# A change to a kernel

A Trainium2 kernel in Tile. Each change is traced through the code before it is run; then its result is given, and at the end why.

## The inputs

From the reference program:

~~~python
D_MODEL = 1024
BATCH = 1
SEQ = 2048
DEPTH = 1
EPS = 1e-6
ML_HEADS = 4
ML_QK = 64
ML_V = 128
ML_CONV = 4
ML_CHUNK = 64
MLA_HEADS = 8
MLA_NOPE = 64
MLA_ROPE = 32
MLA_V = 64
MLA_Q_RANK = 256
MLA_KV_RANK = 128
ROPE_THETA = 10000.0
Q_BLOCK = 128
D_FF = 4 * D_MODEL
ML_WIDTH = ML_HEADS * ML_V
MLA_WIDTH = MLA_HEADS * MLA_V
MIX_WIDTH = ML_WIDTH + MLA_WIDTH
QK_COLS = 2 * ML_HEADS * ML_QK
GATE_COLS = 2 * ML_HEADS
IN_WIDTH = QK_COLS + 2 * ML_WIDTH + GATE_COLS + MLA_Q_RANK + MLA_KV_RANK + MLA_ROPE
kernel_name = 'hybrid_mlstm_mla_sandwich'
_drawn_inputs = setup_inputs
def setup_inputs(seed: int = 0) -> dict:
    key = jax.random.key(seed)
    ks = jax.random.split(key, 20)
    def nrm(k, shape, scale):
        return jax.random.normal(k, shape, jnp.float32) * scale
    def gain(k, shape):
        return 1.0 + 0.05 * jax.random.normal(k, shape, jnp.float32)
    x = nrm(ks[0], (BATCH, SEQ, D_MODEL), 1.0)
    positions = jnp.broadcast_to(jnp.arange(SEQ, dtype=jnp.int32), (BATCH, SEQ))
    b_gates = jnp.concatenate([nrm(ks[3], (DEPTH, ML_HEADS), 0.1),
                               3.0 + nrm(ks[4], (DEPTH, ML_HEADS), 0.1)], axis=-1)
    return {
        'x': x,
        'positions': positions,
        'norm_pre_mix': gain(ks[1], (DEPTH, D_MODEL)),
        'w_in': nrm(ks[2], (DEPTH, D_MODEL, IN_WIDTH), D_MODEL ** -0.5),
        'b_gates': b_gates,
        'conv_w': nrm(ks[5], (DEPTH, ML_CONV, QK_COLS), ML_CONV ** -0.5),
        'conv_b': nrm(ks[6], (DEPTH, QK_COLS), 0.02),
        'ml_head_norm': gain(ks[7], (DEPTH, ML_WIDTH)),
        'q_norm': gain(ks[8], (DEPTH, MLA_Q_RANK)),
        'w_uq': nrm(ks[9], (DEPTH, MLA_Q_RANK, MLA_HEADS * (MLA_NOPE + MLA_ROPE)), MLA_Q_RANK ** -0.5),
        'kv_norm': gain(ks[10], (DEPTH, MLA_KV_RANK)),
        'w_ukv': nrm(ks[11], (DEPTH, MLA_KV_RANK, MLA_HEADS * (MLA_NOPE + MLA_V)), MLA_KV_RANK ** -0.5),
        'w_out': nrm(ks[12], (DEPTH, MIX_WIDTH, D_MODEL), MIX_WIDTH ** -0.5),
        'norm_post_mix': gain(ks[13], (DEPTH, D_MODEL)),
        'norm_pre_mlp': gain(ks[14], (DEPTH, D_MODEL)),
        'w_up': nrm(ks[15], (DEPTH, D_MODEL, D_FF), D_MODEL ** -0.5),
        'w_down': nrm(ks[16], (DEPTH, D_FF, D_MODEL), D_FF ** -0.5),
        'norm_post_mlp': gain(ks[17], (DEPTH, D_MODEL)),
    }
def setup_inputs(seed=0):
    import zlib
    import numpy as np
    out = dict(_drawn_inputs(seed))
    spreads = {}
    factors = {'conv_b': 22.158, 'q_norm': 8.0, 'kv_norm': 4.139, 'ml_head_norm': 8.0}
    for name, (base, spread) in spreads.items():
        noise = np.random.default_rng([zlib.crc32(name.encode()), seed]).standard_normal(out[name].shape)
        drawn = base * np.exp(spread * noise) if base else spread * noise
        out[name] = jnp.asarray(drawn.astype(out[name].dtype))
    for name, factor in factors.items():
        out[name] = (out[name] * factor).astype(out[name].dtype)
    return out
~~~

## The kernel

This version passes the check below. Parts that the changes do not touch are left out, as marked.

~~~python
import math
from contextlib import ExitStack
import numpy as np
import concourse.bass as bass
import concourse.tile as tile
from concourse import mybir
from concourse._compat import with_exitstack
F32 = mybir.dt.float32
F32R = mybir.dt.float32r
I32 = mybir.dt.int32
AF = mybir.ActivationFunctionType
ALU = mybir.AluOpType
AX = mybir.AxisListType
P = 128
SEQ = 2048
DM = 1024
KD = DM // P
TB = 512
NB = SEQ // TB
NT = SEQ // P
EPS = 1e-6
DFF = 4096
NH = 8
QSCALE2 = 96.0
NEG = -3.0e38
XDB = 3
C_CONVW, C_CONVB, C_GPRE, C_HN, C_QN, C_KVN, C_N = 0, 16, 20, 28, 32, 34, 35
K_ID, K_MASK, K_MASKT, K_INV, K_OFF, K_N = 0, 128, 640, 768, 769, 770
R_BG, R_POST, R_PRE, R_POSTM, R_N = 0, 8, 8 + DM, 8 + 2 * DM, 8 + 3 * DM
INV_FREQ_BITS = [
# ... lines 31 to 36 left out
ROUND_MAGIC = float(1.5 * 2**23)
def f32(ap):
    return ap.bitcast(F32)
@with_exitstack
def trunk(ctx: ExitStack, tc: tile.TileContext, x, xT, pos, wu, uqw, ukw, uvw, wout, wup, wdn, cols, rows, consts, out, dbg=None):
    nc = tc.nc
    PSUM = bass.MemoryType.PSUM
    DRAM = bass.MemoryType.DRAM
    vec, act, pool, pe = nc.vector, nc.scalar, nc.gpsimd, nc.tensor
    dma = nc.sync.dma_start
    def mm3(o, ah, al, bh, bl, start, stop):
        pe.matmul(o, ah, bh, start=start, stop=False)
        pe.matmul(o, ah, bl, start=False, stop=False)
        pe.matmul(o, al, bh, start=False, stop=stop)
    def sb(stack, name, bufs, side="left"):
        return stack.enter_context(tc.tile_pool(name=name, bufs=bufs, side=side, reuse_waits="tile"))
    def pp(stack, name, bufs, side="left"):
        return stack.enter_context(tc.tile_pool(name=name, bufs=bufs, side=side, space=PSUM, reuse_waits="tile"))
    top = ctx.enter_context(tc.tile_pool(name="top", bufs=1))
    dram = ctx.enter_context(tc.tile_pool(name="dram", bufs=1, space=DRAM))
    cst = top.tile([P, K_N], F32, tag="cst", name="cst")
    col = top.tile([P, C_N], F32, tag="col", name="col")
# ... lines 59 to 61 left out
    ones = top.tile([P, P], F32, tag="ones", name="ones")
    zeros = top.tile([16, P], F32, tag="zeros", name="zeros")
    mhalf = top.tile([P, 8], F32, tag="mhalf", name="mhalf")
    hT = dram.tile([DM, SEQ], F32, tag="hT", name="hT")
    krd = dram.tile([64, SEQ], F32, tag="krd", name="krd")
    trigd = dram.tile([64, SEQ], F32, tag="trigd", name="trigd")
    cd = dram.tile([3 * P, SEQ], F32, tag="cd", name="cd")
    sumd = dram.tile([NH, SEQ], F32, tag="sumd", name="sumd")
    recd = dram.tile([NH, SEQ], F32, tag="recd", name="recd")
    x1d = dram.tile([SEQ, DM], F32, tag="x1d", name="x1d")
    x1Td = dram.tile([DM, SEQ // 2], F32, tag="x1Td", name="x1Td")
    phr = ExitStack()
    b1 = sb(phr, "b1", 1, "right")
    b2 = sb(phr, "b2", 2, "right")
    ps1 = pp(phr, "ps1", 1, "right")
    ph = ExitStack()
    xp = sb(ph, "xp", 1)
    ld = sb(ph, "ld", 3)
    wp = sb(ph, "wp", 5)
    e2 = sb(ph, "e2", 2)
    psm = pp(ph, "psm", 2)
    dma(col, cols)
    def wload(b, u):
        wr = ld.tile([P, 1024], F32, tag="wr", name=f"wr{b}_{u}")
        dma(wr, wu[u])
        return wr
    def wsplit(b, u, wr):
        h = wp.tile([P, 1024], F32R, tag="wh", name=f"wh{b}_{u}")
        l = wp.tile([P, 1024], F32R, tag="wl", name=f"wl{b}_{u}")
        for e in range(2 if b == 0 and u == 0 else 1):
            s = slice(e * 512, e * 512 + 512) if b == 0 and u == 0 else slice(0, 1024)
            act.copy(h[:, s], wr[:, s])
            vec.tensor_tensor(l[:, s], wr[:, s], f32(h[:, s]), ALU.subtract)
        return h, l
    def xsplit(b):
        xh, xl = [], []
        for k in range(KD):
            xr = ld.tile([P, TB], F32, tag="xr", name=f"xr{b}_{k}")
            dma(xr, xT[k * P : (k + 1) * P, b * TB : (b + 1) * TB])
            bufs = 2 if k < XDB else 1
            h = xp.tile([P, TB], F32R, tag=f"xh{k}", name=f"xh{b}_{k}", bufs=bufs)
            l = xp.tile([P, TB], F32R, tag=f"xl{k}", name=f"xl{b}_{k}", bufs=bufs)
            g = col[:, C_GPRE + k : C_GPRE + k + 1]
            act.activation(h, xr, AF.Copy, scale=g)
            vec.scalar_tensor_tensor(l, xr, g, f32(h), ALU.mult, ALU.subtract)
            xh.append(h)
            xl.append(l)
        return xh, xl
    first = wload(0, 0)
    xs = xsplit(0)
    dma(cst, consts)
    vec.memset(ones, 1.0)
    vec.memset(zeros, 0.0)
    vec.memset(mhalf, -0.5)
    bg = b1.tile([P, 8], F32, tag="bg", name="bg")
    dma(bg, rows[:, R_BG : R_BG + 8].broadcast_to((P, 8)))
    halo = b1.tile([P, 4, 3], F32, tag="halo", name="halo")
    vec.memset(halo, 0.0)
    mrow = b1.tile([1, 20], F32, tag="mrow", name="mrow")
    vec.memset(mrow[:, 16:20], 0.0)
    cst8 = [b1.tile([P, 2, 129], F32, tag=f"C{p}", name=f"C{p}") for p in range(2)]
    for p in range(2):
        pool.memset(cst8[p], 0.0)
    vext = b1.tile([P, 4, 4, 129], F32, tag="vext", name="vext")
    pool.memset(vext[:, :, :, 128:129], 1.0)
    qbd = b1.tile([P, 2, 2, TB], F32, tag="qbd", name="qbd")
    pool.memset(qbd[0:64, :, 1], 0.0)
    pool.memset(qbd[64:128, :, 0], 0.0)
    def bcast_stat(ss, n, mul, add, nm):
        ms = e2.tile([P, n], F32, tag=f"ms{n}", name=f"ms{nm}")
        vec.tensor_scalar(ms, ss, mul, add, ALU.mult, ALU.add)
        rs = e2.tile([P, n], F32, tag=f"rs{n}", name=f"rs{nm}")
        pool.tensor_tensor(rs, ms, mhalf[:, :n], ALU.pow)
        pt = ps1.tile([P, 512], F32, tag="tr", name=f"pt{nm}")
        pe.transpose(pt[:n, :P], rs, ident)
        rr = e2.tile([n, P], F32, tag=f"rr{n}", name=f"rr{nm}")
        vec.tensor_copy(rr, pt[:n, :P])
        dd = dram.tile([1, n * P], F32, tag=f"dd{nm}", name=f"dd{nm}")
        dma(dd.rearrange("o (n p) -> (o n) p", p=P), rr)
        return rs, dd
    def xstats(b):
        ss = e2.tile([P, 4], F32, tag="ssx", name=f"ssx{b}")
        for t in range(4):
            xt = ld.tile([P, DM], F32, tag="wr", name=f"xt{b}_{t}")
            dma(xt, x[(b * 4 + t) * P : (b * 4 + t + 1) * P, :])
            act.activation(xt, xt, AF.Square, accum_out=ss[:, t : t + 1])
        rs, dd = bcast_stat(ss, 4, 1.0 / DM, EPS, f"x{b}")
        bc = e2.tile([P, TB], F32, tag="rsbc", name=f"rsbc{b}")
        dma(bc, dd.broadcast_to((P, TB)))
        return rs, bc
    def rope_tables():
        inv = cst[:, K_INV : K_INV + 1]
        off = cst[:, K_OFF : K_OFF + 1]
        off2 = b1.tile([P, 1], F32, tag="off2", name="off2")
        vec.tensor_scalar(off2, off, 2 * math.pi, None, ALU.mult)
        for q in range(2):
            pi = e2.tile([P, 512], I32, tag="raw", name=f"pi{q}")
            ang = e2.tile([P, 512], F32, tag="cy", name=f"ang{q}")
            kk = e2.tile([P, 512], F32, tag="cth", name=f"kk{q}")
# ... lines 161 to 177 left out
    for b in range(NB):
        rs_x, rs_bc = st_x[b]
        t0 = b * TB
        xh, xl = xs
        def mtile(u, wr=None):
            h, l = wsplit(b, u, wr if wr is not None else wload(b, u))
            ps = psm.tile([P, TB], F32, tag="mm", name=f"mm{b}_{u}")
            for k in range(KD):
                s = slice(k * P, (k + 1) * P)
                mm3(ps, h[:, s], l[:, s], xh[k], xl[k], k == 0, k == KD - 1)
            return ps
        ps = mtile(0, first if b == 0 else None)
        G = e2.tile([P, TB], F32, tag="G", name=f"G{b}", bufs=1)
        vec.tensor_tensor(G, ps, rs_bc, ALU.mult)
        dma(krd[:, t0 : t0 + TB], G[64:128, :])
        gp = ps1.tile([P, 512], F32, tag="tr", name=f"gp{b}")
        for c in range(4):
            pe.transpose(gp[:, c * 8 : c * 8 + 8], G[0:8, c * P : (c + 1) * P], ident[0:8, 0:8])
        gt = b2.tile([P, 4, 8], F32, tag="gt", name=f"gt{b}")
        vec.tensor_tensor(gt, gp[:, 0:32].rearrange("p (c e) -> p c e", e=8), bg.rearrange("p (o e) -> p o e", o=1).broadcast_to((P, 4, 8)), ALU.add)
        st = b2.tile([P, 2, 4, 4], F32, tag="st", name=f"st{b}")
        vec.tensor_copy(st[:, 0], gt[:, :, 0:4])
        fg = gt[:, :, 4:8]
        sm = b2.tile([P, 6, 4, 4], F32, tag="sm", name=f"sm{b}")
        a_, T_, z_, z2, p_, mf = (sm[:, i] for i in range(6))
        vec.scalar_tensor_tensor(a_, fg, -1.0, fg, ALU.mult, ALU.max)
        act.activation(T_, a_, AF.Tanh, scale=0.5)
        vec.tensor_scalar(z_, T_, 3.0, None, ALU.add)
# ... lines 206 to 214 left out
        rp_ = ps1.tile([P, 512], F32, tag="tr", name=f"rp{b}")
        for i in range(2):
            pe.transpose(rp_[0:16, i * P : (i + 1) * P], st[:, i].rearrange("p c h -> p (c h)"), ident)
        R = b2.tile([16, 9, P], F32, tag="R", name=f"R{b}", bufs=1)
# ... lines 219 to 224 left out
        bea = b2.tile([16, 2], F32, tag="bea", name=f"bea{b}")
        vec.tensor_copy(bea[:, 0:1], rb[:, 127:128])
        vec.tensor_tensor(bea[:, 1:2], rb[:, 127:128], rcm[:, 127:128], ALU.add)
        tp = ps1.tile([P, 512], F32, tag="tr", name=f"tp{b}")
        for i in range(2):
            pe.transpose(tp[0:1, i * 16 : i * 16 + 16], bea[:, i : i + 1], ident[0:16, 0:16])
        rw1 = b2.tile([1, 5, 4, 4], F32, tag="rw1", name=f"rw1{b}")
# ... lines 232 to 241 left out
        tp2 = ps1.tile([P, 512], F32, tag="tr", name=f"tp2{b}")
# ... lines 243 to 245 left out
        mc = b2.tile([16, 2], F32, tag="mc", name=f"mc{b}")
        vec.tensor_copy(mc, tp2[0:16, 0:2])
        sp = b2.tile([P, 4, 2], F32, tag="sp", name=f"sp{b}")
# ... lines 249 to 255 left out
        act.activation(rem, rm, AF.Exp, scale=-1.0)
        act.activation(rkw, ru, AF.Exp, bias=mc[:, 1:2])
        wd = dram.tile([2, 16, P], F32, tag=f"wd{b}", name=f"wd{b}")
        dma(wd[0], rw)
        dma(wd[1], riw)
        tp3 = ps1.tile([P, 512], F32, tag="tr", name=f"tp3{b}")
        for i, r in enumerate((ru, rem, rkw)):
            pe.transpose(tp3[:, i * 16 : i * 16 + 16], r, ident[0:16, 0:16])
        tm = b2.tile([P, 3, 4, 4], F32, tag="tm", name=f"tm{b}")
        vec.tensor_copy(tm, tp3[:, 0:48].rearrange("p (a c h) -> p a c h", a=3, c=4))
        kT = b2.tile([P, 2, TB], F32, tag="kT", name=f"kT{b}", bufs=1)
        for t in range(4):
            ps = mtile(1 + t)
            raw = e2.tile([P, TB + 3], F32, tag="raw", name=f"raw{b}_{t}")
# ... lines 270 to 272 left out
            y = e2.tile([P, TB], F32, tag="cy", name=f"cy{b}_{t}")
            th = e2.tile([P, TB], F32, tag="cth", name=f"cth{b}_{t}")
# ... lines 275 to 286 left out
        for c in range(4):
            ps = psm.tile([P, TB], F32, tag="mm", name=f"mv{b}_{c}")
            s = slice(c * P, (c + 1) * P)
            for k in range(KD):
                h, l = vu[k // 2]
                m = slice((k % 2) * 512, (k % 2) * 512 + 512)
                mm3(ps, xh[k][:, s], xl[k][:, s], h[:, m], l[:, m], k == 0, k == KD - 1)
            act.activation(vext[:, c, :, 0:128], ps.rearrange("p (h e) -> p h e", h=4), AF.Copy, scale=rs_x[:, c : c + 1])
        if b + 1 < NB:
            st_x[b + 1] = xstats(b + 1)
        gate = b2.tile([P, 4, TB], F32, tag="gate", name=f"gate{b}", bufs=1)
        for h in range(4):
            ps = mtile(9 + h)
            vec.tensor_tensor(gate[:, h], ps, rs_bc, ALU.mult)
            act.activation(gate[:, h], gate[:, h], AF.Tanh, scale=0.5)
            vec.tensor_scalar(gate[:, h], gate[:, h], 1.0, col[:, C_HN + h : C_HN + h + 1], ALU.add, ALU.mult)
        ssp = ps1.tile([P, 512], F32, tag="tr", name=f"ssp{b}")
        cc = e2.tile([P, 3, TB], F32, tag="cc", name=f"cc{b}", bufs=1)
        for i in range(3):
            ps = mtile(13 + i)
            vec.tensor_tensor(cc[:, i], ps, rs_bc, ALU.mult)
            sq = e2.tile([P, TB], F32, tag="cth", name=f"sq{b}_{i}")
            act.activation(sq, cc[:, i], AF.Square)
            for c in range(4):
                pe.matmul(ssp[:, i * 4 + c : i * 4 + c + 1], sq[:, c * P : (c + 1) * P], ones[:, 0:1], start=True, stop=True)
        ssc = e2.tile([P, 12], F32, tag="ssc", name=f"ssc{b}")
        vec.tensor_copy(ssc, ssp[:, 0:12])
        ss8 = e2.tile([P, 8], F32, tag="ss8", name=f"ss8{b}")
        vec.tensor_tensor(ss8[:, 0:4], ssc[:, 0:4], ssc[:, 4:8], ALU.add)
        vec.tensor_scalar(ss8[:, 0:4], ss8[:, 0:4], QSCALE2 / 256, QSCALE2 * EPS, ALU.mult, ALU.add)
        vec.tensor_scalar(ss8[:, 4:8], ssc[:, 8:12], 1.0 / 128, EPS, ALU.mult, ALU.add)
        _, dd = bcast_stat(ss8, 8, 1.0, 0.0, f"c{b}")
        cbc = e2.tile([P, 2, TB], F32, tag="cbc", name=f"cbc{b}", bufs=1)
        dma(cbc.rearrange("p a t -> p (a t)"), dd.broadcast_to((P, 2 * TB)))
        for i in range(3):
            pool.tensor_tensor(cc[:, i], cc[:, i], cbc[:, i // 2], ALU.mult)
        dma(cd[:, t0 : t0 + TB].rearrange("(i p) t -> p i t", p=P), cc)
        if b + 1 < NB:
            xs = xsplit(b + 1)
        if b == 0:
            rope_tables()
        if b == NB - 1:
            ph.close()
        for c in range(4):
            cs = slice(c * P, (c + 1) * P)
            sps = ps1.tile([P, 4, P], F32, tag="S", name=f"S{b}_{c}", bufs=2)
            for p in range(2):
                pe.matmul(sps[:, 2 * p : 2 * p + 2], kT[:, p, cs], qbd[:, p, :, cs], start=True, stop=True)
            E = b2.tile([P, 4, P], F32, tag="E", name=f"E{b}_{c}")
            dma(
# ... lines 337 to 339 left out
            iwbc = b2.tile([P, 2, P], F32, tag="iwbc", name=f"iwbc{b}_{c}")
# ... lines 341 to 349 left out
            qs = b2.tile([P, 2, P], F32, tag="qs", name=f"qs{b}_{c}")
# ... lines 351 to 353 left out
            num = ps1.tile([P, 2, 512], F32, tag="num", name=f"num{b}_{c}")
# ... lines 355 to 358 left out
            kt = ps1.tile([P, 2, P], F32, tag="kv", name=f"kt{b}_{c}")
            for p in range(2):
                pe.transpose(kt[:, p], kT[:, p, cs], ident)
            kw = b2.tile([P, 2, 2, 64], F32, tag="kw", name=f"kw{b}_{c}")
# ... lines 363 to 366 left out
            for p in range(2):
                kv = ps1.tile([P, 2, 129], F32, tag="kv", name=f"kv{b}_{c}_{p}")
                pe.matmul(kv, kw[:, p], vext[:, c, 2 * p : 2 * p + 2], start=True, stop=True)
                for hh in range(2):
                    s = slice(hh * 64, hh * 64 + 64)
                    vec.scalar_tensor_tensor(cst8[p][s, hh], cst8[p][s, hh], sp[s, c, p : p + 1], kv[s, hh], ALU.mult, ALU.add)
            numv = num[:, :, 0:258].rearrange("p q (e d) -> p q e d", e=2)
            sm2 = b2.tile([P, 5, 2, 2], F32, tag="sm2", name=f"sm2{b}_{c}")
            dp, d2, ssn, t2, rr = (sm2[:, i] for i in range(5))
            vec.tensor_tensor(dp, numv[:, :, :, 128], tm[:, 1, c].rearrange("p (q e) -> p q e", q=2), ALU.max)
            vec.scalar_tensor_tensor(dp, numv[:, :, :, 128], -1.0, dp, ALU.mult, ALU.max)
            jk = b2.tile([P, P], F32, tag="jk", name=f"jk{b}_{c}")
            for h in range(4):
                act.activation(jk, numv[:, h // 2, h % 2, 0:128], AF.Square, accum_out=ssn[:, h // 2, h % 2 : h % 2 + 1])
            vec.tensor_tensor(d2, dp, dp, ALU.mult)
            vec.tensor_scalar(d2, d2, 4 * EPS, None, ALU.mult)
            vec.scalar_tensor_tensor(t2, ssn, 4.0 / 128, d2, ALU.mult, ALU.add)
            pool.tensor_tensor(rr.rearrange("p q e -> p (q e)"), t2.rearrange("p q e -> p (q e)"), mhalf[:, 0:4], ALU.pow)
            hn = b2.tile([P, 2, 2, P], F32, tag="hn", name=f"hn{b}_{c}")
            for q in range(2):
                vec.tensor_tensor(hn[:, q], numv[:, q, :, 0:128], rr[:, q].rearrange("p (e o) -> p e o", o=1).broadcast_to((P, 2, P)), ALU.mult)
            ht = ps1.tile([P, 4, P], F32, tag="S", name=f"ht{b}_{c}", bufs=2)
            for h in range(4):
                pe.transpose(ht[:, h], hn[:, h // 2, h % 2], ident)
            ho = b2.tile([P, 4, P], F32, tag="ho", name=f"ho{b}_{c}")
            vec.tensor_tensor(ho, ht, gate[:, :, cs], ALU.mult)
            dma(hT[0:512, t0 + c * P : t0 + (c + 1) * P].rearrange("(h p) t -> p h t", p=P), ho)
    pa = ExitStack()
    pc = ExitStack()
    av = sb(pa, "av", 1)
    pq = pp(pa, "pq", 1)
    pm = pp(pa, "pm", 1)
    a1 = sb(pc, "a1", 1)
    a2 = sb(pc, "a2", 2)
    trig = a1.tile([P, SEQ], F32, tag="trig", name="trig")
    pool.memset(trig[0:64, :], 1.0)
    dma(trig[64:128, :], trigd)
    def split(nm, src, shape, pl, tag):
        raw = a2.tile(shape, F32, tag="tq", name=f"{nm}r")
        dma(raw, src)
        h = pl.tile(shape, F32R, tag=f"{tag}h", name=f"{nm}h")
        l = pl.tile(shape, F32R, tag=f"{tag}l", name=f"{nm}l")
        act.copy(h, raw)
        vec.tensor_tensor(l, raw, f32(h), ALU.subtract)
        return h, l
    Qh, Ql, Kh, Kl = [], [], [], []
    krt = []
    def qkset(s, pl):
        for lst, n, v in ((Qh, "Qh", None), (Ql, "Ql", 0.0), (Kh, "Kh", 1.0), (Kl, "Kl", 0.0)):
            t = pl.tile([97, SEQ], F32R, tag=f"{n}{s}", name=f"{n}{s}")
            if v is not None:
                pool.memset(f32(t[96:97, :]), v)
            lst.append(t)
    ch, cl = {}, {}
    ukh, ukl = split("uk", ukw, [P, 512], a1, "uk")
    qkset(0, av)
    for b in range(NB):
        bs = slice(b * TB, (b + 1) * TB)
        for i in (2, 0, 1):
            raw = a2.tile([P, TB], F32, tag="tr", name=f"craw{b}_{i}")
            dma(raw, cd[i * P : (i + 1) * P, b * TB : (b + 1) * TB])
            h = a1.tile([P, TB], F32R, tag=f"ch{i}_{b}", name=f"ch{i}_{b}")
            l = a1.tile([P, TB], F32R, tag=f"cl{i}_{b}", name=f"cl{i}_{b}")
            g = col[:, C_QN + i : C_QN + i + 1]
            act.activation(h, raw, AF.Copy, scale=g)
            vec.scalar_tensor_tensor(l, raw, g, f32(h), ALU.mult, ALU.subtract)
            ch[i, b], cl[i, b] = h, l
        G = a2.tile([P, TB], F32, tag="tq", name=f"kG{b}")
        dma(G[64:128, :], krd[:, bs])
        t1 = a2.tile([P, TB], F32, tag="tr", name=f"kt1{b}")
        vec.tensor_tensor(t1[64:96], G[64:96], trig[64:96, bs], ALU.mult)
        vec.tensor_tensor(G[64:96], G[96:128], trig[96:128, bs], ALU.mult)
        pool.tensor_tensor(t1[64:96], t1[64:96], G[64:96], ALU.add)
        act.copy(Kh[0][64:96, bs], t1[64:96])
        vec.tensor_tensor(Kl[0][64:96, bs], t1[64:96], f32(Kh[0][64:96, bs]), ALU.subtract)
    uvh, uvl = split("uv", uvw, [P, 512], a1, "uv")
    Vh = av.tile([P, NT, 4, 66], F32R, tag="Vh", name="Vh")
    Vl = av.tile([P, NT, 4, 66], F32R, tag="Vl", name="Vl")
    pool.memset(f32(Vh[:, :, :, 64:66]), 1.0)
    pool.memset(f32(Vl[:, :, :, 64:66]), 0.0)
    def vpair(g, t):
        m = slice(g * 256, g * 256 + 256)
        ps = pq.tile([P, 2, 256], F32, tag="q", name=f"v{g}_{t}")
        for d in range(2):
            b, o = (t + d) // 4, ((t + d) % 4) * P
            mm3(ps[:, d], ch[2, b][:, o : o + P], cl[2, b][:, o : o + P], uvh[:, m], uvl[:, m], True, True)
        pv = ps.rearrange("p d (h e) -> p d h e", h=4)
        act.copy(Vh[:, t : t + 2, :, 0:64], pv)
        vec.tensor_tensor(Vl[:, t : t + 2, :, 0:64], pv, f32(Vh[:, t : t + 2, :, 0:64]), ALU.subtract)
    uq = {}
    def prep_q(h, b):
        s = h % 2
        if b == 0:
            uq[h] = split(f"uq{h}", uqw[h], [P, 256], a2, "uq")
        uh, ul = uq[h]
        bs = slice(b * TB, (b + 1) * TB)
        ps = pq.tile([P, TB], F32, tag="q", name=f"qq{h}_{b}")
        for k in range(2):
            mm3(ps, uh[:, k * P : (k + 1) * P], ul[:, k * P : (k + 1) * P], ch[k, b], cl[k, b], k == 0, k == 1)
        tq = a2.tile([P, TB], F32, tag="tq", name=f"tq{h}_{b}")
        tr = a2.tile([P, TB], F32, tag="tr", name=f"tr{h}_{b}")
        vec.tensor_tensor(tq[0:96], ps[0:96], trig[0:96, bs], ALU.mult)
        vec.tensor_tensor(tr[64:96], ps[96:128], trig[96:128, bs], ALU.mult)
        pool.tensor_tensor(tq[64:96], tq[64:96], tr[64:96], ALU.add)
        act.copy(Qh[s][0:96, bs], tq[0:96])
        vec.tensor_tensor(Ql[s][0:96, bs], tq[0:96], f32(Qh[s][0:96, bs]), ALU.subtract)
    def prep_k(h, b):
        s = h % 2
        bs = slice(b * TB, (b + 1) * TB)
        ps = pq.tile([P, TB], F32, tag="q", name=f"kk{h}_{b}")
        m = slice(h * 64, h * 64 + 64)
        mm3(ps[0:64], ukh[:, m], ukl[:, m], ch[2, b], cl[2, b], True, True)
        act.copy(Kh[s][0:64, bs], ps[0:64])
        vec.tensor_tensor(Kl[s][0:64, bs], ps[0:64], f32(Kh[s][0:64, bs]), ALU.subtract)
    mps = {}
    mpools = [pm]
    def max_piece(h, qb, j, kb):
        s = h % 2
        if (j, kb) == (0, 0):
            mps[h, qb] = a2.tile([P, 4, 4], F32, tag="mp", name=f"mp{h}_{qb}")
        mp = mps[h, qb]
        q0 = qb * TB + j * P
        n = TB if kb < qb else (j + 1) * P
        ps = mpools[(j + kb) % len(mpools)].tile([P, TB], F32, tag="m", name=f"m{h}_{qb}_{j}_{kb}")
        pe.matmul(ps[:, :n], Qh[s][0:96, q0 : q0 + P], Kh[s][0:96, kb * TB : kb * TB + n], start=True, stop=True)
        if kb < qb:
            vec.tensor_reduce(mp[:, j, kb : kb + 1], ps, axis=AX.X, op=ALU.max)
        else:
            jk = a2.tile([P, TB], F32, tag="jk", name=f"jk{h}_{qb}_{j}", bufs=1)
            vec.tensor_tensor_reduce(
                out=jk[:, :n], in0=ps[:, :n], in1=maskneg[:, 512 - n :], op0=ALU.add, op1=ALU.max, scale=1.0, scalar=NEG,
                accum_out=mp[:, j, kb : kb + 1],
            )
    def max_end(h, qb):
        s = h % 2
        mx = a2.tile([P, 4], F32, tag="mx", name=f"mx{h}_{qb}")
        vec.tensor_reduce(mx, mps[h, qb][:, :, 0 : qb + 1], axis=AX.X, op=ALU.max)
        pt = pq.tile([P, TB], F32, tag="q", name=f"mt{h}_{qb}")
        pe.transpose(pt[0:4, 0:P], mx, ident)
        mr = a2.tile([4, P], F32, tag="mr", name=f"mr{h}_{qb}")
        vec.tensor_copy(mr, pt[0:4, 0:P])
        mw = a2.tile([97, TB], F32, tag="mw", name=f"mw{h}_{qb}", bufs=1)
        for j in range(4):
            dma(mw[96:97, j * P : (j + 1) * P], mr[j : j + 1, :])
        act.activation(Qh[s][96:97, qb * TB : (qb + 1) * TB], mw[96:97], AF.Copy, scale=-1.0)
    def fillers(h):
        f = []
        for b in range(NB):
            f.append(lambda b=b: prep_k(h, b))
            f.append(lambda b=b: prep_q(h, b))
        for qb in range(NB):
            for j in range(4):
                for kb in range(qb + 1):
                    f.append(lambda qb=qb, j=j, kb=kb: max_piece(h, qb, j, kb))
            f.append(lambda qb=qb: max_end(h, qb))
        return f
    f0 = fillers(0)
    for f in f0[:8]:
        f()
    for t in range(0, NT, 2):
        vpair(0, t)
    for f in f0[8:]:
        f()
    phr.close()
    pr = ExitStack()
    ar = sb(pr, "ar", 1, "right")
    ar2 = sb(pr, "ar2", 2, "right")
    pm2 = pp(pr, "pm2", 1, "right")
    pS = pp(pr, "pS", 3, "right")
    po = pp(pr, "po", 2, "right")
    mpools.append(pm2)
    qkset(1, ar)
    for b in range(NB):
        bs = slice(b * TB, (b + 1) * TB)
        act.copy(Kh[1][64:96, bs], f32(Kh[0][64:96, bs]))
        act.copy(Kl[1][64:96, bs], f32(Kl[0][64:96, bs]))
    def attend(h, qb, fill):
        s, hv = h % 2, h % 4
        o = po.tile([P, TB], F32, tag="o", name=f"o{h}_{qb}")
        last = 4 * qb + 3
        late = []
        def step(kt):
            j = max(0, kt - 4 * qb)
            n = TB - j * P
            q0, k0 = qb * TB + j * P, kt * P
            S = pS.tile([P, TB], F32, tag="S", name=f"S{h}_{qb}_{kt}")
            qs, ks = slice(q0, q0 + n), slice(k0, k0 + P)
            mm3(S[:, :n], Kh[s][:, ks], Kl[s][:, ks], Qh[s][:, qs], Ql[s][:, qs], True, True)
            if kt >= 4 * qb:
                vec.tensor_tensor(S[:, 0:P], S[:, 0:P], maskT, ALU.add)
            p = ar2.tile([P, TB], F32, tag="p", name=f"p{h}_{qb}_{kt}")
            hi = ar2.tile([P, TB], F32R, tag="ph", name=f"ph{h}_{qb}_{kt}", bufs=4)
            lo = ar2.tile([P, TB], F32R, tag="pl", name=f"pl{h}_{qb}_{kt}", bufs=4)
            act.activation(hi[:, :n], S[:, :n], AF.Exp)
            act.activation(p[:, :n], S[:, :n], AF.Exp)
            (pool if kt % 4 == 3 else vec).tensor_tensor(lo[:, :n], p[:, :n], f32(hi[:, :n]), ALU.subtract)
            def pv():
                oo = o[0:66, j * P :]
                pe.matmul(oo, Vh[:, kt, hv, :], hi[:, :n], start=(kt == 0), stop=False)
                pe.matmul(oo, Vl[:, kt, hv, :], hi[:, :n], start=False, stop=False)
                pe.matmul(oo, Vh[:, kt, hv, :], lo[:, :n], start=False, stop=(kt == last))
            return pv
        def end():
            ot = ar2.tile([65, TB], F32, tag="ot", name=f"ot{h}_{qb}")
            act.copy(ot, o[0:65])
            bs = slice(qb * TB, (qb + 1) * TB)
            dma(hT[512 + h * 64 : 576 + h * 64, bs], ot[0:64])
            dma(sumd[h : h + 1, bs], ot[64:65])
        for kt in range(last + 1):
            yield step(kt), (end if kt == last else None)
    LAG = 2
    late = []
    def drain(n):
        while len(late) > n:
            pv, end = late.pop(0)
            pv()
            if end is not None:
                end()
    for h in range(NH):
        fill = fillers(h + 1) if h + 1 < NH else []
        if h == 4:
            fill = [lambda t=t: vpair(1, t) for t in range(4, NT, 2)] + fill
        total, done, n = len(fill), 0, 0
        for qb in range(NB):
            for item in attend(h, qb, fill):
                late.append(item)
                n += 1
                want = min(total, -(-total * n // 38))
                while done < want:
                    fill[done]()
                    done += 1
                drain(LAG)
        if h == 3:
            drain(0)
            for t in range(0, 4, 2):
                vpair(1, t)
        if h == NH - 1:
            drain(0)
        if h >= 1 or h == NH - 1:
            for g in ([h - 1] if h < NH - 1 else [h - 1, h]):
                sm = ar2.tile([P, 16], F32, tag="rsm", name=f"rsm{g}")
                dma(sm, sumd[g].rearrange("(p e) -> p e", e=16))
                vec.reciprocal(sm, sm)
                dma(recd[g].rearrange("(p e) -> p e", e=16), sm)
# ... lines 611 to 613 left out
    if dbg == "p2":
        for i in range(4):
            nc.sync.dma_start(out[i * 512 : (i + 1) * 512].rearrange("r d -> (r d)"), hT[i * 256 : (i + 1) * 256].rearrange("r d -> (r d)"))
        nc.sync.dma_start(out[0:16].rearrange("r d -> (r d)"), recd.rearrange("r d -> (r d)"))
        return
    HB = SEQ // 2
    FC = 2
    NF = DFF // P
    mlp = sb(ctx, "mlp", 1)
    x1h = [[mlp.tile([P, TB], F32R, tag=f"x1h{k}_{s}", name=f"x1h{k}_{s}") for s in range(2)] for k in range(KD)]
    x1l = [[mlp.tile([P, TB], F32R, tag=f"x1l{k}_{s}", name=f"x1l{k}_{s}") for s in range(2)] for k in range(KD)]
    ss2 = mlp.tile([P, NT], F32, tag="ss2", name="ss2")
    gcol = mlp.tile([P, KD], F32, tag="gcol", name="gcol")
    nc.sync.dma_start(gcol, rows[:, R_PRE : R_PRE + DM].rearrange("o (k p) -> p (o k)", p=P))
    with ExitStack() as ph:
# ... lines 629 to 632 left out
        gpost = o1.tile([P, DM], F32, tag="gpost", name="gpost")
        nc.sync.dma_start(gpost, rows[:, R_POST : R_POST + DM].broadcast_to((P, DM)))
        woh, wol = [], []
        def load_wo(k):
            raw = o2.tile([P, DM], F32, tag="wor", name=f"wor{k}")
            nc.sync.dma_start(raw, wout[k * P : (k + 1) * P, :])
            h = o1.tile([P, DM], F32R, tag=f"woh{k}", name=f"woh{k}")
            l = o1.tile([P, DM], F32R, tag=f"wol{k}", name=f"wol{k}")
            act.copy(h, raw)
            vec.tensor_tensor(l, raw, f32(h), ALU.subtract)
            woh.append(h)
            wol.append(l)
        GT = 2
        for blk in range(NB):
            x1s = []
            for gi in range(4 // GT):
# ... lines 649 to 651 left out
                pss = [pmm.tile([P, 2, 512], F32, tag="mm", name=f"op{t0}_{t}") for t in range(GT)]
                for k in range(KD):
                    if blk == 0 and gi == 0:
                        load_wo(k)
                    raw = o2.tile([P, n], F32, tag="hr", name=f"hr{t0}_{k}")
                    nc.sync.dma_start(raw, hT[k * P : (k + 1) * P, t0 : t0 + n])
                    if k >= 4:
                        rb = o2.tile([P, n], F32, tag="rb", name=f"rb{t0}_{k}")
# ... lines 660 to 663 left out
                    h = o1.tile([P, n], F32R, tag=f"hh{k}", name=f"hh{t0}_{k}")
                    l = o1.tile([P, n], F32R, tag=f"hl{k}", name=f"hl{t0}_{k}")
# ... lines 666 to 672 left out
                for t in range(GT):
                    ti = t0 // P + t
                    ps = pss[t].rearrange("p c d -> p (c d)")
                    sm = o2.tile([P, 4], F32, tag="osm", name=f"osm{ti}")
                    y1 = o2.tile([P, DM], F32, tag="y1", name=f"y1{ti}", bufs=1)
# ... lines 678 to 680 left out
                    xt = o2.tile([P, DM], F32, tag="xt", name=f"xt{ti}")
                    nc.sync.dma_start(xt, x[ti * P : (ti + 1) * P, :])
                    x1 = o1.tile([P, DM], F32, tag=f"x1{ti % 5}", name=f"x1{ti}")
# ... lines 684 to 688 left out
            for k in range(KD):
                pt = ptr.tile([P, 4, P], F32, tag="t", name=f"xtr{blk}_{k}")
# ... lines 691 to 697 left out
                else:
                    xg = o2.tile([P, TB], F32, tag="xg", name=f"xg{blk}_{k}")
# ... lines 700 to 705 left out
    with ExitStack() as ph:
# ... lines 707 to 711 left out
        gpm = m1.tile([P, DM], F32, tag="gpm", name="gpm")
        nc.sync.dma_start(gpm, rows[:, R_POSTM : R_POSTM + DM].broadcast_to((P, DM)))
        v2 = m1.tile([P, NT], F32, tag="v2", name="v2")
        vec.tensor_scalar(v2, ss2, 1.0 / DM, EPS, ALU.mult, ALU.add)
        vec.reciprocal(v2, v2)
        y = m1.tile([P, HB // P, DM], F32, tag="y", name="y")
        def weight(nm, src, tag, bufs):
            raw = m2.tile([P, DM], F32, tag="wr", name=f"{nm}r")
            nc.sync.dma_start(raw, src)
            h = m2.tile([P, DM], F32R, tag=f"{tag}h", name=f"{nm}h", bufs=bufs)
            l = m2.tile([P, DM], F32R, tag=f"{tag}l", name=f"{nm}l", bufs=bufs)
            act.copy(h, raw)
            vec.tensor_tensor(l, raw, f32(h), ALU.subtract)
            return h, l
        def up(hb, f):
            uh, ul = weight(f"u{hb}_{f}", wup[f], "u", 2)
            hh = m3.tile([P, HB], F32R, tag="hh", name=f"hh{hb}_{f}")
            hl = m3.tile([P, HB], F32R, tag="hl", name=f"hl{hb}_{f}")
            for s in range(2):
                ps = pu.tile([P, TB], F32, tag="u", name=f"pu{hb}_{f}_{s}")
# ... lines 732 to 734 left out
                r = m2.tile([P, TB], F32, tag="r", name=f"r{hb}_{f}_{s}")
# ... lines 736 to 741 left out
        def finish(hb, t):
            ti = hb * 8 + t
            sm = m2.tile([P, 4], F32, tag="fsm", name=f"fsm{ti}")
            jk = m2.tile([P, DM], F32, tag="wr", name=f"fj{ti}")
# ... lines 746 to 751 left out
            xt = m2.tile([P, DM], F32, tag="wr", name=f"fx{ti}")
# ... lines 753 to 756 left out
        for hb in range(2):
            if hb == 1:
                for k in range(KD):
                    for s in range(2):
                        raw = m2.tile([P, TB], F32, tag="r", name=f"xr{k}_{s}")
                        nc.sync.dma_start(raw, x1Td[k * P : (k + 1) * P, s * TB : (s + 1) * TB])
                        h = mlp.tile([P, TB], F32R, tag=f"x1h{k}_{s}", name=f"x1h{k}_{s}b")
                        l = mlp.tile([P, TB], F32R, tag=f"x1l{k}_{s}", name=f"x1l{k}_{s}b")
# ... lines 765 to 768 left out
            for c in range(NF // FC):
# ... lines 770 to 776 left out
                for t in range(HB // P):
                    ts = slice(t * P, (t + 1) * P)
                    for e in range(2):
                        m = slice(e * 512, e * 512 + 512)
                        ps = pd.tile([P, 512], F32, tag="d", name=f"pd{hb}_{c}_{t}_{e}")
# ... lines 782 to 793 left out
    def unit(c):
        return c.reshape(KD, P, P).transpose(1, 0, 2).reshape(P, KD * P)
# ... lines 796 to 810 left out
    uvw = np.ascontiguousarray(ukv[:, :, 64:].reshape(P, 512))
    wup = np.ascontiguousarray(a["w_up"][0].reshape(KD, P, DFF // P, P).transpose(2, 1, 0, 3).reshape(DFF // P, P, DM))
    def cv(v):
        return v.reshape(-1, P).T
# ... lines 815 to 842 left out
def build(arrays, dbg=None):
    import concourse.bacc as bacc
    nc = bacc.Bacc("TRN2", target_bir_lowering=False, num_devices=1)
    args = [
        nc.dram_tensor(f"in_{n}_dram", v.shape, mybir.dt.from_np(v.dtype), kind="ExternalInput").ap() for n, v in arrays.items()
    ]
    out = nc.dram_tensor("out_0_dram", (SEQ, DM), F32, kind="ExternalOutput").ap()
    with tile.TileContext(nc) as tc:
        trunk(tc, *args, out, dbg=dbg)
    return nc
def kernel(**inputs):
    from concourse.bass_utils import run_bass_kernel_spmd
    arrays = prepare(inputs)
    nc = build(arrays)
    r = run_bass_kernel_spmd(nc, [{f"in_{n}_dram": v for n, v in arrays.items()}], core_ids=[0])
    return r.results[0]["out_0_dram"].reshape(1, SEQ, DM)
~~~

## The check

Each version is built for the chip and then run in the instruction-level simulator with its race detector on. The run must end, and the outputs must be finite and agree with the reference within bounds. A version can fail by a data race, a semaphore race, a deadlock, NaN or inf, wrong values, a read of memory that it has not written, or a refusal by the build. The simulator fills memory that was never written with NaN and refuses most reads of bytes that still belong to an earlier tile. Tile gives a tile its slot at its first write; tiles of one tag take their slots in the order in which the code first writes them, while other ready work may be reordered; a deadlock over slots is found when the kernel is built. The race detector takes semaphore waits and drains, with what follows from them, as order. Queue order serves between TensorE's matmuls and transposes, except in the row-tile case below; on another engine it does not order a compute instruction's write after an earlier compute instruction's read, whatever the distance. It also counts as data races, when nothing orders them, two engines on one PSUM bank and 32-partition quadrant, reads included; two matmuls from different row tiles of one tiling mode into one bank and quadrant; and two Pool instructions in which different Q7 cores both read or both write the same 16 partitions, the cores being counted from each operand's start partition. A wait on an engine's compute instruction covers its earlier compute instructions. Most reads of SBUF or PSUM bytes last written under another tensor's name are refused, padding included.

## Change 1, to the kernel above

~~~diff
--- before.py
+++ after.py
@@ -63,9 +63,9 @@
     zeros = top.tile([16, P], F32, tag="zeros", name="zeros")
     mhalf = top.tile([P, 8], F32, tag="mhalf", name="mhalf")
     hT = dram.tile([DM, SEQ], F32, tag="hT", name="hT")
-    krd = dram.tile([64, SEQ], F32, tag="krd", name="krd")
+    krds = [dram.tile([64, TB], F32, tag=f"krd{b}", name=f"krd{b}") for b in range(NB)]
     trigd = dram.tile([64, SEQ], F32, tag="trigd", name="trigd")
-    cd = dram.tile([3 * P, SEQ], F32, tag="cd", name="cd")
+    cds = [dram.tile([3 * P, TB], F32, tag=f"cd{b}", name=f"cd{b}") for b in range(NB)]
     sumd = dram.tile([NH, SEQ], F32, tag="sumd", name="sumd")
     recd = dram.tile([NH, SEQ], F32, tag="recd", name="recd")
     x1d = dram.tile([SEQ, DM], F32, tag="x1d", name="x1d")
@@ -88,8 +88,8 @@
     def wsplit(b, u, wr):
         h = wp.tile([P, 1024], F32R, tag="wh", name=f"wh{b}_{u}")
         l = wp.tile([P, 1024], F32R, tag="wl", name=f"wl{b}_{u}")
-        for e in range(2 if b == 0 and u == 0 else 1):
-            s = slice(e * 512, e * 512 + 512) if b == 0 and u == 0 else slice(0, 1024)
+        for e in range(2 if b == 0 and u == 13 else 1):
+            s = slice(e * 512, e * 512 + 512) if b == 0 and u == 13 else slice(0, 1024)
             act.copy(h[:, s], wr[:, s])
             vec.tensor_tensor(l[:, s], wr[:, s], f32(h[:, s]), ALU.subtract)
         return h, l
@@ -107,7 +107,7 @@
             xh.append(h)
             xl.append(l)
         return xh, xl
-    first = wload(0, 0)
+    first = wload(0, 13)
     xs = xsplit(0)
     dma(cst, consts)
     vec.memset(ones, 1.0)
@@ -186,10 +186,31 @@
                 s = slice(k * P, (k + 1) * P)
                 mm3(ps, h[:, s], l[:, s], xh[k], xl[k], k == 0, k == KD - 1)
             return ps
-        ps = mtile(0, first if b == 0 else None)
+        ssp = ps1.tile([P, 512], F32, tag="tr", name=f"ssp{b}")
+        cc = e2.tile([P, 3, TB], F32, tag="cc", name=f"cc{b}", bufs=1)
+        for i in range(3):
+            ps = mtile(13 + i, first if b == 0 and i == 0 else None)
+            vec.tensor_tensor(cc[:, i], ps, rs_bc, ALU.mult)
+            sq = e2.tile([P, TB], F32, tag="cth", name=f"sq{b}_{i}")
+            act.activation(sq, cc[:, i], AF.Square)
+            for c in range(4):
+                pe.matmul(ssp[:, i * 4 + c : i * 4 + c + 1], sq[:, c * P : (c + 1) * P], ones[:, 0:1], start=True, stop=True)
+        ssc = e2.tile([P, 12], F32, tag="ssc", name=f"ssc{b}")
+        vec.tensor_copy(ssc, ssp[:, 0:12])
+        ss8 = e2.tile([P, 8], F32, tag="ss8", name=f"ss8{b}")
+        vec.tensor_tensor(ss8[:, 0:4], ssc[:, 0:4], ssc[:, 4:8], ALU.add)
+        vec.tensor_scalar(ss8[:, 0:4], ss8[:, 0:4], QSCALE2 / 256, QSCALE2 * EPS, ALU.mult, ALU.add)
+        vec.tensor_scalar(ss8[:, 4:8], ssc[:, 8:12], 1.0 / 128, EPS, ALU.mult, ALU.add)
+        _, dd = bcast_stat(ss8, 8, 1.0, 0.0, f"c{b}")
+        cbc = e2.tile([P, 2, TB], F32, tag="cbc", name=f"cbc{b}", bufs=1)
+        dma(cbc.rearrange("p a t -> p (a t)"), dd.broadcast_to((P, 2 * TB)))
+        for i in range(3):
+            vec.scalar_tensor_tensor(cc[:, i], cc[:, i], col[:, C_QN + i : C_QN + i + 1], cbc[:, i // 2], ALU.mult, ALU.mult)
+        dma(cds[b].rearrange("(i p) t -> p i t", p=P), cc)
+        ps = mtile(0)
         G = e2.tile([P, TB], F32, tag="G", name=f"G{b}", bufs=1)
         vec.tensor_tensor(G, ps, rs_bc, ALU.mult)
-        dma(krd[:, t0 : t0 + TB], G[64:128, :])
+        dma(krds[b], G[64:128, :])
         gp = ps1.tile([P, 512], F32, tag="tr", name=f"gp{b}")
         for c in range(4):
             pe.transpose(gp[:, c * 8 : c * 8 + 8], G[0:8, c * P : (c + 1) * P], ident[0:8, 0:8])
@@ -300,27 +321,6 @@
             vec.tensor_tensor(gate[:, h], ps, rs_bc, ALU.mult)
             act.activation(gate[:, h], gate[:, h], AF.Tanh, scale=0.5)
             vec.tensor_scalar(gate[:, h], gate[:, h], 1.0, col[:, C_HN + h : C_HN + h + 1], ALU.add, ALU.mult)
-        ssp = ps1.tile([P, 512], F32, tag="tr", name=f"ssp{b}")
-        cc = e2.tile([P, 3, TB], F32, tag="cc", name=f"cc{b}", bufs=1)
-        for i in range(3):
-            ps = mtile(13 + i)
-            vec.tensor_tensor(cc[:, i], ps, rs_bc, ALU.mult)
-            sq = e2.tile([P, TB], F32, tag="cth", name=f"sq{b}_{i}")
-            act.activation(sq, cc[:, i], AF.Square)
-            for c in range(4):
-                pe.matmul(ssp[:, i * 4 + c : i * 4 + c + 1], sq[:, c * P : (c + 1) * P], ones[:, 0:1], start=True, stop=True)
-        ssc = e2.tile([P, 12], F32, tag="ssc", name=f"ssc{b}")
-        vec.tensor_copy(ssc, ssp[:, 0:12])
-        ss8 = e2.tile([P, 8], F32, tag="ss8", name=f"ss8{b}")
-        vec.tensor_tensor(ss8[:, 0:4], ssc[:, 0:4], ssc[:, 4:8], ALU.add)
-        vec.tensor_scalar(ss8[:, 0:4], ss8[:, 0:4], QSCALE2 / 256, QSCALE2 * EPS, ALU.mult, ALU.add)
-        vec.tensor_scalar(ss8[:, 4:8], ssc[:, 8:12], 1.0 / 128, EPS, ALU.mult, ALU.add)
-        _, dd = bcast_stat(ss8, 8, 1.0, 0.0, f"c{b}")
-        cbc = e2.tile([P, 2, TB], F32, tag="cbc", name=f"cbc{b}", bufs=1)
-        dma(cbc.rearrange("p a t -> p (a t)"), dd.broadcast_to((P, 2 * TB)))
-        for i in range(3):
-            pool.tensor_tensor(cc[:, i], cc[:, i], cbc[:, i // 2], ALU.mult)
-        dma(cd[:, t0 : t0 + TB].rearrange("(i p) t -> p i t", p=P), cc)
         if b + 1 < NB:
             xs = xsplit(b + 1)
         if b == 0:
@@ -375,7 +375,7 @@
             dp, d2, ssn, t2, rr = (sm2[:, i] for i in range(5))
             vec.tensor_tensor(dp, numv[:, :, :, 128], tm[:, 1, c].rearrange("p (q e) -> p q e", q=2), ALU.max)
             vec.scalar_tensor_tensor(dp, numv[:, :, :, 128], -1.0, dp, ALU.mult, ALU.max)
-            jk = b2.tile([P, P], F32, tag="jk", name=f"jk{b}_{c}")
+            jk = b2.tile([P, P], F32, tag="jk", name=f"jk{b}_{c}", bufs=1)
             for h in range(4):
                 act.activation(jk, numv[:, h // 2, h % 2, 0:128], AF.Square, accum_out=ssn[:, h // 2, h % 2 : h % 2 + 1])
             vec.tensor_tensor(d2, dp, dp, ALU.mult)
@@ -388,7 +388,7 @@
             ht = ps1.tile([P, 4, P], F32, tag="S", name=f"ht{b}_{c}", bufs=2)
             for h in range(4):
                 pe.transpose(ht[:, h], hn[:, h // 2, h % 2], ident)
-            ho = b2.tile([P, 4, P], F32, tag="ho", name=f"ho{b}_{c}")
+            ho = b2.tile([P, 4, P], F32, tag="ho", name=f"ho{b}_{c}", bufs=1)
             vec.tensor_tensor(ho, ht, gate[:, :, cs], ALU.mult)
             dma(hT[0:512, t0 + c * P : t0 + (c + 1) * P].rearrange("(h p) t -> p h t", p=P), ho)
     pa = ExitStack()
@@ -419,27 +419,26 @@
             lst.append(t)
     ch, cl = {}, {}
     ukh, ukl = split("uk", ukw, [P, 512], a1, "uk")
+    uvh, uvl = split("uv", uvw, [P, 512], a1, "uv")
     qkset(0, av)
-    for b in range(NB):
+    def latents(b):
         bs = slice(b * TB, (b + 1) * TB)
         for i in (2, 0, 1):
-            raw = a2.tile([P, TB], F32, tag="tr", name=f"craw{b}_{i}")
-            dma(raw, cd[i * P : (i + 1) * P, b * TB : (b + 1) * TB])
+            raw = a2.tile([P, TB], F32, tag="craw", name=f"craw{b}_{i}")
+            dma(raw, cds[b][i * P : (i + 1) * P, :])
             h = a1.tile([P, TB], F32R, tag=f"ch{i}_{b}", name=f"ch{i}_{b}")
             l = a1.tile([P, TB], F32R, tag=f"cl{i}_{b}", name=f"cl{i}_{b}")
-            g = col[:, C_QN + i : C_QN + i + 1]
-            act.activation(h, raw, AF.Copy, scale=g)
-            vec.scalar_tensor_tensor(l, raw, g, f32(h), ALU.mult, ALU.subtract)
+            act.copy(h, raw)
+            pool.tensor_tensor(l, raw, f32(h), ALU.subtract)
             ch[i, b], cl[i, b] = h, l
         G = a2.tile([P, TB], F32, tag="tq", name=f"kG{b}")
-        dma(G[64:128, :], krd[:, bs])
+        dma(G[64:128, :], krds[b])
         t1 = a2.tile([P, TB], F32, tag="tr", name=f"kt1{b}")
         vec.tensor_tensor(t1[64:96], G[64:96], trig[64:96, bs], ALU.mult)
         vec.tensor_tensor(G[64:96], G[96:128], trig[96:128, bs], ALU.mult)
         pool.tensor_tensor(t1[64:96], t1[64:96], G[64:96], ALU.add)
         act.copy(Kh[0][64:96, bs], t1[64:96])
         vec.tensor_tensor(Kl[0][64:96, bs], t1[64:96], f32(Kh[0][64:96, bs]), ALU.subtract)
-    uvh, uvl = split("uv", uvw, [P, 512], a1, "uv")
     Vh = av.tile([P, NT, 4, 66], F32R, tag="Vh", name="Vh")
     Vl = av.tile([P, NT, 4, 66], F32R, tag="Vl", name="Vl")
     pool.memset(f32(Vh[:, :, :, 64:66]), 1.0)
@@ -492,7 +491,7 @@
         if kb < qb:
             vec.tensor_reduce(mp[:, j, kb : kb + 1], ps, axis=AX.X, op=ALU.max)
         else:
-            jk = a2.tile([P, TB], F32, tag="jk", name=f"jk{h}_{qb}_{j}", bufs=1)
+            jk = a2.tile([P, TB], mybir.dt.bfloat16, tag="jk", name=f"jk{h}_{qb}_{j}", bufs=1)
             vec.tensor_tensor_reduce(
                 out=jk[:, :n], in0=ps[:, :n], in1=maskneg[:, 512 - n :], op0=ALU.add, op1=ALU.max, scale=1.0, scalar=NEG,
                 accum_out=mp[:, j, kb : kb + 1],
@@ -509,24 +508,29 @@
         for j in range(4):
             dma(mw[96:97, j * P : (j + 1) * P], mr[j : j + 1, :])
         act.activation(Qh[s][96:97, qb * TB : (qb + 1) * TB], mw[96:97], AF.Copy, scale=-1.0)
-    def fillers(h):
-        f = []
-        for b in range(NB):
-            f.append(lambda b=b: prep_k(h, b))
-            f.append(lambda b=b: prep_q(h, b))
+    def block_items(h, qb):
+        f = [lambda: prep_k(h, qb), lambda: prep_q(h, qb)]
+        for j in range(4):
+            for kb in range(qb + 1):
+                f.append(lambda j=j, kb=kb: max_piece(h, qb, j, kb))
+        f.append(lambda: max_end(h, qb))
+        if h == 0:
+            f += [lambda t=t: vpair(0, t) for t in range(4 * qb, 4 * qb + 4, 2)]
+            f.insert(0, lambda: latents(qb))
+        return f
+    items, blocks = [], []
+    for h in range(NH):
         for qb in range(NB):
-            for j in range(4):
-                for kb in range(qb + 1):
-                    f.append(lambda qb=qb, j=j, kb=kb: max_piece(h, qb, j, kb))
-            f.append(lambda qb=qb: max_end(h, qb))
-        return f
-    f0 = fillers(0)
-    for f in f0[:8]:
-        f()
-    for t in range(0, NT, 2):
-        vpair(0, t)
-    for f in f0[8:]:
-        f()
+            n = len(blocks)
+            items += [(n, f) for f in block_items(h, qb)]
+            blocks += [(h, qb)] * (4 * qb + 4)
+    done = 0
+    def run_items(n):
+        nonlocal done
+        while done < len(items) and done < n:
+            items[done][1]()
+            done += 1
+    run_items(sum(1 for d, _ in items if d == 0))
     phr.close()
     pr = ExitStack()
     ar = sb(pr, "ar", 1, "right")
@@ -540,11 +544,10 @@
         bs = slice(b * TB, (b + 1) * TB)
         act.copy(Kh[1][64:96, bs], f32(Kh[0][64:96, bs]))
         act.copy(Kl[1][64:96, bs], f32(Kl[0][64:96, bs]))
-    def attend(h, qb, fill):
+    def attend(h, qb):
         s, hv = h % 2, h % 4
         o = po.tile([P, TB], F32, tag="o", name=f"o{h}_{qb}")
         last = 4 * qb + 3
-        late = []
         def step(kt):
             j = max(0, kt - 4 * qb)
             n = TB - j * P
@@ -567,7 +570,7 @@
                 pe.matmul(oo, Vh[:, kt, hv, :], lo[:, :n], start=False, stop=(kt == last))
             return pv
         def end():
-            ot = ar2.tile([65, TB], F32, tag="ot", name=f"ot{h}_{qb}")
+            ot = ar2.tile([65, TB], F32, tag="ot", name=f"ot{h}_{qb}", bufs=1)
             act.copy(ot, o[0:65])
             bs = slice(qb * TB, (qb + 1) * TB)
             dma(hT[512 + h * 64 : 576 + h * 64, bs], ot[0:64])
@@ -582,32 +585,33 @@
             pv()
             if end is not None:
                 end()
+    def recips(h):
+        sm = ar2.tile([P, 16], F32, tag="rsm", name=f"rsm{h}")
+        dma(sm, sumd[h].rearrange("(p e) -> p e", e=16))
+        vec.reciprocal(sm, sm)
+        dma(recd[h].rearrange("(p e) -> p e", e=16), sm)
+    LEAD, PACE = 6, len(blocks) - 40
+    v2 = []
+    n, total, start = 0, len(items), done
     for h in range(NH):
-        fill = fillers(h + 1) if h + 1 < NH else []
-        if h == 4:
-            fill = [lambda t=t: vpair(1, t) for t in range(4, NT, 2)] + fill
-        total, done, n = len(fill), 0, 0
         for qb in range(NB):
-            for item in attend(h, qb, fill):
+            if h == 4 and qb == 0:
+                drain(0)
+                v2 = [lambda t=t: vpair(1, t) for t in range(0, NT, 2)]
+                v2.pop(0)()
+                v2.pop(0)()
+            for item in attend(h, qb):
                 late.append(item)
                 n += 1
-                want = min(total, -(-total * n // 38))
-                while done < want:
-                    fill[done]()
-                    done += 1
+                need = sum(1 for d, _ in items if d <= n + LEAD)
+                run_items(max(need, start + (total - start) * n // PACE))
+                if v2:
+                    v2.pop(0)()
                 drain(LAG)
-        if h == 3:
-            drain(0)
-            for t in range(0, 4, 2):
-                vpair(1, t)
-        if h == NH - 1:
-            drain(0)
-        if h >= 1 or h == NH - 1:
-            for g in ([h - 1] if h < NH - 1 else [h - 1, h]):
-                sm = ar2.tile([P, 16], F32, tag="rsm", name=f"rsm{g}")
-                dma(sm, sumd[g].rearrange("(p e) -> p e", e=16))
-                vec.reciprocal(sm, sm)
-                dma(recd[g].rearrange("(p e) -> p e", e=16), sm)
+        if h >= 1:
+            recips(h - 1)
+    drain(0)
+    recips(NH - 1)
     pr.close()
     pc.close()
     pa.close()
~~~

### Trace

1. Hunks in order.
 - DRAM: `krd` and `cd` become per-block `krds[b]` [64,512] and `cds[b]` [384,512].
 - `wsplit` and `first`: the halved split moves from unit 0 to unit 13.
 - The latent part (units 13 to 15, `ssp`, `cc`, `ss8`, `cbc`) moves to the head of each block. The Pool multiply becomes `vec.scalar_tensor_tensor` with the `col` gain.
 - `jk` and `ho` in `b2` go to one buffer.
 - `uv` split earlier; the latent loop becomes `latents(b)`, with new tag `craw`, `act.copy`, and a Pool subtract.
 - `jk` in `max_piece` becomes bfloat16.
 - `fillers` becomes `block_items`, `items`, `blocks`, `run_items`. The prelude runs only the items with `d == 0`.
 - `attend` loses `fill`; `ot` has one buffer. The driver is paced by `LEAD` and `PACE`; `vpair(1, ·)` runs from `v2`; `recips` is split out.

2. DRAM names. `cds[b]` is written whole by `dma(cds[b].rearrange(...), cc)`, 3 × 128 rows × 512, and read as `cds[b][i*P:(i+1)*P, :]`. `krds[b]` gets `G[64:128, :]`, 64 rows × 512, and is read into `G[64:128, :]`. Writers and shapes match for b = 0..3, and Tile orders each DMA pair.

3. Unit 13 first. At b = 0, i = 0, `mtile(13, first)` consumes the `wr` tile loaded by `wload(0, 13)`. `wsplit` runs e = 0,1 over 0:512 and 512:1024, so all of `h` and `l` are written. `mtile(0)` loads its own unit and copies 0:1024. No weight is exchanged.

4. PSUM `tr`, one slot in `ps1`. `ssp` is written by 12 column matmuls, each start and stop, and read by `vec.tensor_copy(ssc, ssp[:, 0:12])`. Only then does `bcast_stat` write `pt`, then `gp`. No older `tr` tile is read after a newer one is written, so no slot cycle is seen. `cc` and `cbc` have one buffer, and their last readers come before the next block's writes.

5. Gain. `col[:, C_QN + i]` for i = 0,1,2 is column 32, 33, 34; 34 is `C_KVN`, and `C_N` is 35. The product cc·g·cbc equals the old value after the gain. Both inputs are SBUF at partition 0 and the scalar is [P,1], legal on Vector. `latents` then only splits, so the gain is applied once.

6. One-buffer `jk` and `ho`. `jk` is a discard output on Scalar. `ho` is written by Vector and read by its DMA; the next trip waits for that DMA. Only time is lost.

7. `latents` operands. `craw` is written by DMA before `act.copy`. The Pool subtract has SBUF operands only, all [128,512] from partition 0, so each Q7 core works on its own partitions and the Scalar result is awaited through Tile. Legal.

8. `jk` as bfloat16 in `max_piece`. The result used is `accum_out` into fp32 `mp`; the elementwise output is discarded. The accumulation is a max, computed in fp32 internally. Whether the builder objects to the narrow main output cannot be settled from the printed lines; some small doubt stays.

9. Space in the attention phase, per partition.
 - `av`: 4×8192 + 2×16896 = 66560.
 - `a1`: 8192 + 4096 + 4096 + 24×2048 = 65536.
 - `a2`: `tq`, `tr`, `craw` 12288; `uq` 4096; `mp` 128; `mx` 64; `jk` 1024; `mr` 1024; `mw` 2048: 20672.
 - `ar`: 32768. `ar2`: 4096 + 8192 + 8192 + 2048 + 128 = 22656.
 - Named `top` tiles with 32-byte padding: 3104 + 160 + 512 + 512 + 32 = 4320.
 
 Sum 212512 bytes. The Trainium skill, page "SBUF — State Buffer", gives about 208 KiB usable, 212992 bytes. That leaves a few hundred bytes, if left-out lines 59 to 61 only name views of `cst`. The growth is 3072 − 2048 = 1024 bytes. It fits on that count. The earlier overlap with `b1` and `b2` grows by 3072 − 512 − 2048 = 512 bytes; that total cannot be formed.

10. Items. Head 0 has 10, 14, 18, 22 items per block, 64 in all; later heads have 7, 11, 15, 19, 52 in all. Total 64 + 7×52 = 428. A head has 4+8+12+16 = 40 steps, so `len(blocks)` = 320 and `PACE` = 280. The `d` values for head 0 are 0, 4, 12, 24, so `start` = 10.

11. Are Q and K ready before use? Step index i is traced when n = i, for i ≥ 1 after items with d ≤ i + 6 have run. Step 4 needs d = 4, which already ran at n = 1 (limit 7). Step 40 needs d = 40, run at n = 34. In `block_items`, `latents(qb)` precedes `prep_k` through `insert(0, ...)`, and the `vpair(0, ·)` items of that block are included. The items of every block used by `attend` have run by then.

12. Can a head h+2 item overwrite set h%2 too early? Its first item has index 116 + 52h and must not run before n = 40(h+1). At h = 5, n = 239: 10 + 418×239 // 280 = 366, below 376. At h = 0, n = 39: 82 (by `need`), below 116. At h = 3, n = 159: 247, below 272. Sets are not overwritten before their last `S` is traced.

13. V for the second group. At h = 4, `drain(0)` issues all old `pv`, then t = 0 and 2 write tiles 0..3. The first four steps add t = 4, 6, 8, 10, so tile kt is always written before its `pv`. Python scope also holds: `done` is assigned in `trunk` before `run_items` is defined with `nonlocal`, and the later `v2` tile just rebinds a finished list.

14. What did the removed full loop supply to later code? Formerly `for b in range(NB)` wrote `Kh[0][64:96, bs]` and `Kl[0][64:96, bs]` for all four blocks. Now `run_items(sum(1 for d, _ in items if d == 0))` runs ten items, the block (0,0) only, so only `latents(0)` runs, writing columns 0:512. Next comes the unchanged code:
`act.copy(Kh[1][64:96, bs], f32(Kh[0][64:96, bs]))`, for b = 0..3.
 - b = 0: columns 0:512, written.
 - b = 1: columns 512:1024. Their only writer is `latents(1)`, the first item with d = 4, traced at n = 1 inside the head loop, later than this copy.
 - b = 3: columns 1536:2048. `latents(3)` has d = 24 and comes later still.

15. Does anything else fill those bytes? `qkset` memsets only row 96 of `Kh` and `Kl`. `prep_k` writes rows 0:64. Neither covers rows 64:96. Since the copy is traced before `latents(1)`, Tile sees no producer to wait for; it makes the later write wait for this read instead. Reordering cannot rescue it. The memory is left-side space that closed pools such as `xp` used, so it holds earlier tiles' bytes or NaN. `Kh[1]` rows 64:96 are never rewritten for blocks 1 to 3, so odd heads would also lack their rope keys.

16. Ranking. The copy at b = 1 reads unwritten bytes of `Kh[0]` on every schedule, before the attention of head 0. The refusals considered (bfloat16 `jk`, the margin of a few hundred bytes) are only possible. The forecast is that the simulator stops at this copy with a read of memory not written under that tile's name. NaN and wrong scores would be later consequences.

Verdict before the run: it reads memory that it has not written, or goes out of bounds (chance of passing: 3 in 100).

### Result

The version read memory that it had not written, or went out of bounds.

~~~text
RuntimeError: Attempt to read data for sbuf tensor Kh0_4195 (id: 622) accessed memory that's potentially conflicting with
  - xh3_2_2957 (line 102, id: 450)
~~~

## Trying a fix

Steps 14 and 15 found this. The message's `Kh0` is `Kh[0]`; its conflicting `xh3_2`, created at line 102, is block 2's k = 3 split in closed pool `xp`. Each odd-head key copy, high and low, must follow its `latents(b)`; `prep_k(1, b)` always does.

~~~diff
--- before.py
+++ after.py
@@ -478,4 +478,7 @@
         act.copy(Kh[s][0:64, bs], ps[0:64])
         vec.tensor_tensor(Kl[s][0:64, bs], ps[0:64], f32(Kh[s][0:64, bs]), ALU.subtract)
+        if h == 1:
+            act.copy(Kh[1][64:96, bs], f32(Kh[0][64:96, bs]))
+            act.copy(Kl[1][64:96, bs], f32(Kl[0][64:96, bs]))
     mps = {}
     mpools = [pm]
@@ -541,8 +544,4 @@
     mpools.append(pm2)
     qkset(1, ar)
-    for b in range(NB):
-        bs = slice(b * TB, (b + 1) * TB)
-        act.copy(Kh[1][64:96, bs], f32(Kh[0][64:96, bs]))
-        act.copy(Kl[1][64:96, bs], f32(Kl[0][64:96, bs]))
     def attend(h, qb):
         s, hv = h % 2, h % 4
~~~

All head 0 items precede head 1's, so every `latents(b)` is traced before `prep_k(1, b)`. `qkset(1, ar)` precedes the head loop, and each copy precedes that block's `max_piece` and `attend` reads. Later heads rewrite only rows 0:64, so rows 64:96 remain valid. No tile or space is added. The remaining risk is a fault later in the run that the stop hid, such as the bfloat16 `jk` or a race; the recounted head pacing looks sound. Chance of passing: 86 in 100.

The patched version passed the check.

The patched version passed, so the refused read is gone and the bfloat16 `jk`, the pacing and the space total hold in the build and the simulator; it was not run on a chip. The patch cures the fault and gives up no part of the change. By reading, the end of `latents(b)` for b > 0 would also serve, with block 0's copies kept after `qkset(1, ar)`. The cause's "block 2's k = 3 split" is false: `name=f"xh{b}_{k}"` makes it block 3's k = 2.

## Why change 1 failed

The rule comes from the check: most reads of bytes that still belong to an earlier tile are refused, this one included. In the original kernel the whole `for b in range(NB)` loop filled rows 64:96 of `Kh[0]` and `Kl[0]` before they were copied to the second key set. On a chip (not run) rows 64:96 of `Kh[1]` and `Kl[1]` would hold stale data for blocks 1 to 3, and odd heads would use wrong rope keys.

The trace in hindsight. The forecast was right. Step 14 decided it by asking what the removed full loop supplied to the unchanged copies; step 15 excluded `qkset` and `prep_k` as writers of rows 64:96 and noted that the later write cannot be the read's producer. The recount agrees: 428 items, `start` 10, 320 steps, `PACE` 280, 366 against 376 at n = 239, and 212512 bytes against about 208 KiB. The space sum in step 9 rested on left-out lines declaring no further tile. That the failing version reached a simulator read settles the build doubts about the bfloat16 `jk` and about space; the patched version keeps both. For the refused read, the message settles step 15's "earlier tiles' bytes or NaN" as the former.

To carry over. When a loop that fills a persistent tile is split into items run on demand, list every reader of that tile, the unchanged ones included, and check that the items already run at that point cover each slice it reads.
